# A change to a kernel

A Trainium2 kernel in raw Bass. Each change is traced through the code before it is run; then its result is given, and at the end why.

## The inputs

From the reference program:

~~~python
D_MODEL = 1024
BATCH = 1
SEQ = 1024
DEPTH = 1
DEC_BATCH = 8
DEC_SEQ = 8
PAST_LEN = 2048
PAGE_SIZE = 128
GLA_HEADS = 4
GLA_DK = 128
GLA_DV = 256
GLA_RANK = 16
GLA_TAU = 16.0
GLA_CHUNK = 64
SWA_HEADS = 16
SWA_KV_HEADS = 2
SWA_GROUP = SWA_HEADS // SWA_KV_HEADS
SWA_HEAD_DIM = 64
WINDOW = 128
SWA_BLOCK = WINDOW
PEER_HEADS = 8
PEER_NKEYS = 128
PEER_N_EXPERTS = PEER_NKEYS * PEER_NKEYS
PEER_QDIM = 256
PEER_HALF = PEER_QDIM // 2
PEER_TOPK = 16
PEER_BLOCK = 256
EPS = 1e-6
GLA_QK = GLA_HEADS * GLA_DK
GLA_V = GLA_HEADS * GLA_DV
SWA_Q = SWA_HEADS * SWA_HEAD_DIM
SWA_KV = SWA_KV_HEADS * SWA_HEAD_DIM
IN_SIZES = (GLA_QK, GLA_QK, GLA_V, GLA_V, GLA_RANK, SWA_Q, SWA_KV, SWA_KV, D_MODEL, D_MODEL)
IN_WIDTH = sum(IN_SIZES)
kernel_name = "gla_swa_sink_peer_hybrid_step"
_drawn_inputs = setup_inputs
def setup_inputs(seed: int = 0) -> dict:
    key = jax.random.key(seed)
    ks = jax.random.split(key, 24)
    f32 = jnp.float32
    nrm = lambda k, shp, s: jax.random.normal(k, shp, f32) * s
    win_buf = min(WINDOW, PAST_LEN)
    return {
        "x_prompt": nrm(ks[0], (BATCH, SEQ, D_MODEL), 1.0),
        "x_sample": nrm(ks[1], (DEC_BATCH, DEC_SEQ, D_MODEL), 1.0),
        "cache_win_k": nrm(ks[2], (DEPTH, DEC_BATCH, win_buf, SWA_KV_HEADS, SWA_HEAD_DIM), 1.0),
        "cache_win_v": nrm(ks[3], (DEPTH, DEC_BATCH, win_buf, SWA_KV_HEADS, SWA_HEAD_DIM), 1.0),
        "state_gla": nrm(ks[4], (DEPTH, DEC_BATCH, GLA_HEADS, GLA_DK, GLA_DV), 1.0),
        "norm_mix": 1.0 + nrm(ks[5], (DEPTH, D_MODEL), 0.02),
        "w_in": nrm(ks[6], (DEPTH, D_MODEL, IN_WIDTH), D_MODEL ** -0.5),
        "gla_w_decay": nrm(ks[7], (DEPTH, GLA_RANK, GLA_QK), GLA_RANK ** -0.5),
        "gla_b_decay": nrm(ks[8], (DEPTH, GLA_QK), 0.1),
        "gla_norm": 1.0 + nrm(ks[9], (DEPTH, GLA_DV), 0.02),
        "swa_sinks": nrm(ks[10], (DEPTH, SWA_HEADS), 0.5),
        "w_branch_a": nrm(ks[11], (DEPTH, GLA_V, D_MODEL), GLA_V ** -0.5),
        "w_branch_b": nrm(ks[12], (DEPTH, SWA_Q, D_MODEL), SWA_Q ** -0.5),
        "w_out": nrm(ks[13], (DEPTH, D_MODEL, D_MODEL), D_MODEL ** -0.5),
        "norm_ffn": 1.0 + nrm(ks[14], (DEPTH, D_MODEL), 0.02),
        "peer_w_q": nrm(ks[15], (DEPTH, D_MODEL, PEER_HEADS * PEER_QDIM), D_MODEL ** -0.5),
        "peer_keys1": nrm(ks[16], (DEPTH, PEER_HEADS, PEER_NKEYS, PEER_HALF), PEER_HALF ** -0.5),
        "peer_keys2": nrm(ks[17], (DEPTH, PEER_HEADS, PEER_NKEYS, PEER_HALF), PEER_HALF ** -0.5),
        "peer_u": nrm(ks[18], (DEPTH, PEER_N_EXPERTS, D_MODEL), D_MODEL ** -0.5),
        "peer_v": nrm(ks[19], (DEPTH, PEER_N_EXPERTS, D_MODEL), PEER_HEADS ** -0.5),
        "norm_final": 1.0 + nrm(ks[20], (D_MODEL,), 0.02),
    }
def setup_inputs(seed=0):
    import zlib
    import numpy as np
    out = dict(_drawn_inputs(seed))
    spreads = {}
    factors = {'gla_norm': 3.549, 'swa_sinks': 8.0, 'norm_final': 8.688, 'norm_ffn': 3.212}
    for name, (base, spread) in spreads.items():
        noise = np.random.default_rng([zlib.crc32(name.encode()), seed]).standard_normal(out[name].shape)
        drawn = base * np.exp(spread * noise) if base else spread * noise
        out[name] = __import__('jax').numpy.asarray(drawn.astype(out[name].dtype))
    for name, factor in factors.items():
        out[name] = (out[name] * factor).astype(out[name].dtype)
    return out
~~~

## The kernel

This version passes the check below. Parts that the changes do not touch are left out, as marked.

~~~python
import math
from contextlib import ExitStack
import concourse.bass as bass
from concourse import mybir
F32 = mybir.dt.float32
F32R = mybir.dt.float32r
U32 = mybir.dt.uint32
ALU = mybir.AluOpType
ACT = mybir.ActivationFunctionType
AX_X = mybir.AxisListType.X
P = 128
D = 1024
KT = D // P
SEQ = 1024
SEQS = 8
STEPS = 8
NSAMP = SEQS * STEPS
TOK = SEQ + NSAMP
TILES = SEQ // P
BANK = 512
GLA_HEADS, DK, DV, RANK = 4, 128, 256, 16
SUB = 16
# ... lines 23 to 25 left out
SWA_HEADS, KV_HEADS, HD, WINDOW = 16, 2, 64, 128
GROUP = SWA_HEADS // KV_HEADS
MASKED = -1e30
HEADS, NKEYS, HALF, TOPK = 8, 128, 128, 16
# ... lines 30 to 32 left out
def wait(eng, sem, value):
    if not isinstance(value, int) or value > 0:
        eng.wait_ge(sem, value)
class Chain:
    def __init__(self, eng, sem):
        self.eng, self.sem, self.n = eng, sem, 0
    def step(self, ins):
        ins.then_inc(self.sem, 1)
        self.n += 1
# ... lines 42 to 53 left out
WIDTH = 2 * P
SMALL = RANK + 2 * KV_HEADS * HD
KV = KV_HEADS * HD
LAST = TILES
# ... lines 58 to 66 left out
        self.first, self.count = first, count
# ... lines 68 to 71 left out
        self.tiles0 = before.tiles0 + before.count if before else 0
# ... lines 73 to 93 left out
    def at(self, x):
        return self.base + self.stretch * x
# ... lines 96 to 103 left out
def merged(*streams):
    waiting = []
    for n, stream in enumerate(streams):
        place = next(stream, None)
        if place is not None:
            waiting.append((place, n, stream))
    while waiting:
        first = min(waiting, key=lambda item: item[:2])
        waiting.remove(first)
        place = next(first[2], None)
        if place is not None:
            waiting.append((max(place, first[0]), first[1], first[2]))
GROUP_TILES = 3
FEED_TILES = ((0,), (1, 2), (3, 4, 5), (6, 7, 8))
MIX_PHASES = ((0, 1, 2), (3, 4, 5), (6, 7))
FEEDS = len(FEED_TILES)
# ... lines 120 to 130 left out
def layer_stage(nc, sem, i_, o_, z_tok, z_feat, z_kv, z_kT, z_b, oa_rows, ob_cols, h_rows, xn_rows, scores):
    QSCALE = DK ** -0.5
    U_RING, V_RING = 8, 8
# ... lines 134 to 137 left out
    with ExitStack() as ctx:
        def sb(name, shape, dt=F32):
            return ctx.enter_context(nc.sbuf_tensor(name, shape, dt))
        def pb(name, shape):
            return ctx.enter_context(nc.psum_tensor(name, shape, F32))
        ident = sb("ident", [P, P])
        iota16 = sb("iota16", [P, TOPK])
        keep = sb("keep", [P, 2, P])
        S = sb("S", [P, GLA_HEADS, DV])
# ... lines 147 to 161 left out
                r.stat = sb(tag + "stat", [P, n // P, 4])
# ... lines 163 to 173 left out
        u_ring = sb("e_u_rows", [P, U_RING, D])
# ... lines 175 to 197 left out
        stat = sb("e_stat", [P, 8])
# ... lines 199 to 211 left out
        A = shared(first_fill)
        xn = [xn0, sb("e_xn1", [P, D])]
# ... lines 214 to 220 left out
        def mix_fill(r, sb):
# ... lines 222 to 229 left out
            r.sq = sb("sq", [P, KT, P])
            r.kk = sb("kk", [P, KV_HEADS, 2, P])
            r.vv = sb("vv", [P, 2, KV])
            r.mask = sb("mask", [P, 2, 2 * P])
# ... lines 234 to 240 stand in the diff
            r.kp = sb("kp", [P, 2, P])
            r.kpT = sb("kpT", [P, 2, P])
            r.scm = sb("scm", [P, 2, P])
            r.s = sb("s", [P, SWA_HEADS, 2 * P])
            r.m = sb("m", [P, 4, SWA_HEADS])
            r.e_sum = sb("e_sum", [P, SWA_HEADS])
            r.pT = sb("pT", [P, 2, 4, P])
        def sample_fill(r, sb):
            N = NSAMP
# ... lines 250 to 281 left out
        def feed_fill(r, sb):
# ... lines 283 to 292 left out
            r.s_sb = sb("f_s_sb", [P, 2, GROUP_TILES, 2 * NKEYS])
            r.stat = sb("f_stat", [P, GROUP_TILES, 4])
# ... lines 295 to 303 stand in the diff
        early_ps = [o_ps[:, 0:BANK], o_ps[:, BANK:D], tr_bank[:, :]]
        late_ps = [X[:, 0:BANK], X[:, BANK:D], O[:, 0:BANK]]
        z_ps = [O[:, BANK:D], U[:, :]]
        t_ps = [bank.rearrange("p (k n) -> p k n", k=4) for bank in z_ps]
        w_ps = [X[:, 0:BANK], X[:, BANK:D]]
        q_ps = [O[:, 0:BANK], O[:, BANK:D]]
# ... lines 310 to 321 left out
        xl_ready = sem("j_xl_ready")
# ... lines 323 to 330 left out
        z_taken = sem("j_z_taken")
        abs_done = sem("j_abs")
# ... lines 333 to 338 stand in the diff
        vv_in = sem("m_vv_in")
        vgate_in = sem("m_vgate_in")
        gate_ready = sem("m_gate_ready")
        s_done = sem("m_s_done")
        s_taken = sem("m_s_taken")
# ... lines 344 to 348 left out
        pT_ready = sem("m_pT_ready")
# ... lines 350 to 352 left out
        sc_done = sem("m_sc_done")
        kpT_ready = sem("m_kpT_ready")
        scm_ready = sem("m_scm_ready")
        su_done = sem("m_su_done")
        S_ready = sem("m_S_ready")
        o_done = sem("m_o_done")
        m_sq = sem("m_sq")
        m_rt_in = sem("m_rt_in")
        m_rt = sem("m_rt")
        oa_ready = sem("m_oa_ready")
# ... lines 363 to 365 left out
        obT_ready = sem("m_obT_ready")
# ... lines 367 to 397 left out
        f_s_done = sem("f_s_done")
# ... lines 399 to 404 stand in the diff
        picked_ready = sem("e_picked_ready")
# ... lines 406 to 416 left out
        u_got = [sem(f"e_u_got{s}") for s in range(U_RING)]
        v_got = [sem(f"e_v_got{s}") for s in range(V_RING)]
        u_used = sem("e_u_used")
# ... lines 420 to 427 left out
        sstep = sem("s_vstep")
# ... lines 429 to 453 left out
        def norm_at(g, i):
            return wo_at(g, WO_PIECES - 1, i) + 8.0
        def q_at(g, h, half):
            return norm_at(g, size(g) - 1) + 11.5 + wide(g) * (2 * h + half)
# ... lines 458 to 461 left out
        mix_at, feed_at, spans = {}, {}, [Span(0, GROUP_TILES, None, 0.0, 1.0)]
        early = spans[0]
        place = max(early.decay_x + 52.0, early.item_x[early.items_until("sq") - 1] + 14.0)
# ... lines 465 to 470 left out
        place = feed_at[1][0] + (feed_us(1) + 6.0) * feed_at[1][1]
        for g in range(2, FEEDS):
            stretch = (1.05, 1.25)[g - 2]
            spans.append(Span(GROUP_TILES * (g - 1), GROUP_TILES, spans[-1], place, stretch))
            place = spans[-1].end() + 8.0
# ... lines 476 to 482 left out
            place = feed_at[g][0] + (feed_us(g) + 6.0) * stretch
        rooms += 2 * [project_room("jb_", BLOCK)]
        def feed(g, x):
            base, stretch = feed_at[g]
            return base + stretch * x
        def mix(t, x):
            base, stretch = mix_at[t]
            return base + stretch * x
        def sample(x):
            base, stretch = sample_at
            return base + stretch * x
# ... lines 494 to 505 left out
        def at(t, h=0, k=0.0):
            if t < LAST:
                return at_slot((t * HEADS + h) * TOPK + k)
            if t == LAST:
                return at_slot(LAST * P + (h * (TOPK // 2) + k) * 1.5)
            return at_slot(LAST * P + P * 0.75 + (h * TOPK + k) * 0.5)
# ... lines 512 to 517 left out
        def slots(t):
            return TOPK // 2 if t == LAST else TOPK
# ... lines 520 to 608 left out
        def decay_at(g, j):
            return g.at(g.decay_x + 10.0 * g.blocks * j)
# ... lines 611 to 766 left out
        def project_products(pe, g, r):
# ... lines 768 to 781 left out
            def rows(start, width):
# ... lines 783 to 813 left out
        def project_decay(pe, g, r):
            for j in range(GLA_HEADS):
                yield decay_at(g, j)
                pe.wait_ge(staged, g.item0 + g.count + 2 * g.blocks)
                pe.wait_ge(j_consts, 48 * (g.index + 1))
                pe.wait_ge(xl_ready, 2 * (g.tiles0 + g.count))
                for b in range(g.blocks):
                    done = GLA_HEADS * g.blocks0 + g.blocks * j + b
                    if j:
                        pe.wait_ge(z_taken, done - g.blocks + 1)
                    pe.matmul(z_ps[b][:, 0:BLOCK], r.w_decay[:, j * DK:(j + 1) * DK], r.low[:, b * BLOCK:(b + 1) * BLOCK],
                              start=True, stop=True).then_inc(z_done, 1)
        def load_gla(sp, t):
            s = t % 2
            wait(sp, su_done, GLA_HEADS * (t - 1))
            cols = slice(t * P, (t + 1) * P)
            for dst, src in ((M.b, z_b[:, :, cols]), (M.k, z_feat[4:8, :, cols]), (M.q, z_feat[0:4, :, cols])):
# ... lines 831 to 837 stand in the diff
                             z_kT[:, start_col:start_col + width].rearrange("(g d) n -> d g n", g=KV_HEADS)).then_inc(swa_in, 16)
# ... lines 839 to 875 left out
        def mix_out(sp, t):
            yield mix(t, 71.0)
            sp.wait_ge(oa_ready, t + 1)
            sp.dma_start(oa_rows[t], M.oa[:, :]).then_inc(oa_stored, 16)
            yield mix(t, 81.5)
            sp.wait_ge(obT_ready, 2 * (t + 1))
            sp.dma_start(ob_cols[t].rearrange("p (k n) -> p k n", k=KT), M.obT[:, t % GROUP_TILES, :, :]).then_inc(ob_stored, 16)
        def mix_copies(sp):
# ... lines 884 to 889 left out
                             z_kv[SEQ:TOK, new:new + KV].rearrange("(b s) c -> b s c", s=STEPS)).then_inc(out_copied, 16)
# ... lines 891 to 900 stand in the diff
            i, s = GLA_HEADS * t + h, t % 2
# ... lines 902 to 909 stand in the diff
            act.activation(M.qt[:, h % 2, :], M.qt[:, h % 2, :], ACT.Exp)
            act.activation(M.eb[:, h % 2, :], M.b[:, s, h, :], ACT.Exp)
            act.activation(M.kp[:, h % 2, :], M.b[:, s, h, :], ACT.Exp, bias=M.b[:, s, h, P - 1:P], scale=-1.0).then_inc(ex_done, 1)
        def norm_squares(act, r, t, n):
            for h in range(GLA_HEADS):
                if h == 0:
# ... lines 916 to 921 stand in the diff
        def mix_act(act, t):
# ... lines 923 to 925 left out
            for h in range(SWA_HEADS):
# ... lines 927 to 929 left out
                act.activation(M.s[:, h, :], M.s[:, h, :], ACT.Exp, bias=M.m[:, 1, h:h + 1], accum_out=M.e_sum[:, h:h + 1])
            act.activation(M.m[:, 2, :], M.m[:, 2, :], ACT.Exp).then_inc(e_done, 1)
            for h in range(GLA_HEADS):
# ... lines 933 to 939 stand in the diff
                if h == 1:
                    for k in range(SWA_HEADS):
                        yield mix(t, 51.0 + 0.1 * k)
                        if k == 0:
# ... lines 944 to 980 stand in the diff
            if kept(g):
                eng.wait_ge(oa_turned, 2 * t)
            else:
                eng.wait_ge(oa_stored, 16 * (i + 1))
        def exponents(dve, chain, t, h):
# ... lines 986 to 988 left out
            wait(dve, sc_done, i - 1)
# ... lines 990 to 993 left out
        def rescale(dve, chain, t, h):
# ... lines 995 to 999 left out
            wait(dve, o_done, i - 1)
            chain.step(dve.scalar_tensor_tensor(out=M.qt[:, h % 2, :], in0=M.qt[:, h % 2, :], scalar=EXP_CLAMP,
                                                in1=M.q[:, s, h, :], op0=ALU.min, op1=ALU.mult))
            chain.step(dve.tensor_tensor(M.qb[:, h % 2, :], M.q[:, s, h, :], M.eb[:, h % 2, :], ALU.mult))
            dve.tensor_tensor(M.kp[:, h % 2, :], M.k[:, s, h, :], M.kp[:, h % 2, :], ALU.mult).then_inc(kq_ready, 1)
# ... lines 1005 to 1011 stand in the diff
            dve.scalar_tensor_tensor(out=S[:, h, :], in0=S[:, h, :], scalar=M.eb[:, h % 2, P - 1:P],
                                     in1=update(h), op0=ALU.mult, op1=ALU.add).then_inc(S_ready, 1)
        def gate_of(r, t):
            return r.gate if t == TILES else hold[:, 1, t % GROUP_TILES, :]
        def gate_norm(dve, r, t, n):
# ... lines 1017 to 1021 left out
            dve.tensor_tensor(gate[0:n, :].rearrange("p (h e) -> p h e", h=GLA_HEADS),
# ... lines 1023 to 1029 stand in the diff
            chain.link(dve.reciprocal(r.stat[0:n, 3, :], r.stat[0:n, 2, :]))
# ... lines 1031 to 1037 stand in the diff
            last.then_inc(oa_ready, 1)
        def mix_dve(dve, chain, t):
            yield mix(t, 0.0)
            exponents(dve, chain, t, 0)
            if t == 0:
                dve.memset(M.kk[:, :, 0, :], 0.0).then_inc(zeroed, 1)
                dve.memset(M.vv[:, 0, :], 0.0).then_inc(zeroed, 1)
            yield mix(t, 2.6)
            exponents(dve, chain, t, 1)
            if mix_first(t):
# ... lines 1048 to 1065 stand in the diff
            rescale(dve, chain, t, 0)
            yield mix(t, 27.5)
# ... lines 1068 to 1100 left out
            yield mix(t, 66.0)
            norm_out(dve, chain, M, t, P)
# ... lines 1103 to 1126 stand in the diff
                yield mix(t, 4.5 + 2.2 * i)
                if i == 0:
                    if t == 0:
# ... lines 1130 to 1151 stand in the diff
                yield mix(t, (35.4, 43.2, 55.0, 61.2)[h])
                gla_update(pe, t, h)
            for i in range(SWA_HEADS // 2 + 1):
                yield mix(t, 64.0 + 1.8 * i)
                if i == 0:
# ... lines 1157 to 1166 stand in the diff
                    n = i - 1
                    pe.wait_ge(pT_ready, 8 * t + n + 1)
                    if n == 4:
                        pe.wait_ge(obT_ready, 2 * t + 1)
# ... lines 1171 to 1177 stand in the diff
                    elif n == 7:
                        last.then_inc(ob_done, 1)
        HEADS0, PAIRS0 = GLA_HEADS * TILES, 8 * TILES
# ... lines 1181 to 1186 left out
        def sample_loads(sp):
            r, cols = N_, slice(SEQ, TOK)
            yield sample(-4.0)
            sp.wait_ge(oa_stored, 16 * (TILES - FEED_TILES[KEPT][0]))
            sp.wait_ge(ob_stored, 16 * (TILES - FEED_TILES[KEPT][0]))
            sp.wait_ge(S_ready, HEADS0)
# ... lines 1193 to 1266 left out
        def sample_dve(dve, chain):
# ... lines 1268 to 1290 left out
            for h in range(GLA_HEADS):
# ... lines 1292 to 1303 left out
                if h == 2:
                    dve.wait_ge(n_ins, 16 * 11)
                    dve.tensor_copy(r.sq_seq[:, :, :, :], r.sq[:, :, :].rearrange("d h (b s) -> d b h s", s=STEPS)).then_inc(n_sq_ready, 1)
                if h == 3:
                    gate_norm(dve, r, TILES, N)
                for seq in range(SEQS):
                    yield sample(22.0 * h + 15.5 + 0.7 * seq)
                    if seq == 0:
                        dve.wait_ge(o_done, HEADS0 + h + 1)
                    dve.wait_ge(su_done, HEADS0 + SEQS * h + seq + 1)
                    dve.scalar_tensor_tensor(out=r.st[:, h % 2, seq, :], in0=r.st[:, h % 2, seq, :],
                                             scalar=r.last_e[:, h % 2, seq:seq + 1], in1=state_place(seq),
                                             op0=ALU.mult, op1=ALU.add).then_inc(S_ready, 1)
            yield sample(90.5)
            norm_mean(dve, r, TILES, N)
            yield sample(92.5)
            norm_out(dve, chain, r, TILES, N)
# ... lines 1321 to 1327 stand in the diff
            yield sample(101.3)
            chain.settle()
            chain.step(dve.tensor_scalar(r.m[:, 1, :], r.m[:, 0, :], -1.0, None, ALU.mult))
            dve.tensor_tensor(r.m[:, 2, :], r.sink[:, :].to_broadcast([P, SEQS]), r.m[:, 0, :], ALU.subtract).then_inc(neg_ready, 1)
            yield sample(107.5)
            dve.wait_ge(e_done, TILES + 1)
            chain.link(dve.tensor_tensor(r.m[:, 3, :], r.e_sum[:, :], r.m[:, 2, :], ALU.add))
            chain.link(dve.reciprocal(r.m[:, 3, :], r.m[:, 3, :]))
            dve.tensor_tensor(r.s[:, :, :], r.s[:, :, :], r.m[:, 3, :].unsqueeze(2).to_broadcast([P, SEQS, KEYS]),
                              ALU.mult).then_inc(p_ready, 1)
        def sample_pe(pe):
            r, N = N_, NSAMP
            for h in range(GLA_HEADS):
                vh = r.v[0:N, h * DV:(h + 1) * DV]
                yield sample(22.0 * h + 5.5)
                pe.wait_ge(kq_ready, HEADS0 + h + 1)
                if h:
                    pe.wait_ge(scm_ready, HEADS0 + h)
# ... lines 1346 to 1351 stand in the diff
                pe.wait_ge(scm_ready, HEADS0 + h + 1)
                pe.wait_ge(n_st_in, 16 * (h + 1))
                pe.matmul(O[0:N, h * DV:(h + 1) * DV], r.scm[:, :], vh, start=True, stop=False)
# ... lines 1355 to 1357 left out
                last.then_inc(o_done, 1)
                for seq in range(SEQS):
                    yield sample(22.0 * h + 14.7 + 0.7 * seq)
                    if h or seq >= 2:
                        pe.wait_ge(S_ready, HEADS0 + SEQS * h + seq - 1)
                    pe.matmul(state_place(seq), r.kpm[:, seq, :], vh, start=True, stop=True).then_inc(su_done, 1)
            yield sample(92.0)
            pe.wait_ge(S_ready, HEADS0 + SEQS * GLA_HEADS)
# ... lines 1366 to 1383 left out
            for seq in range(SEQS):
# ... lines 1385 to 1388 left out
                for g in range(KV_HEADS):
                    for j in range(2):
                        rows = lambda t: t[:, seq, g * HD:(g + 1) * HD].rearrange("k (h s) -> k h s", s=STEPS)[:, j:GROUP:2, :]
# ... lines 1392 to 1536 left out
        def feed_residual(dve, g):
            for c in range(WO_PIECES):
                for i in range(size(g)):
# ... lines 1540 to 1544 left out
                    cols = slice(c * WIDTH, (c + 1) * WIDTH)
                    dve.tensor_tensor(room(g).hs[:, i, cols], room(g).hs[:, i, cols], merge_ps(g)[item % 2][:, 0:WIDTH], ALU.add).then_inc(h_ready, 1)
        def feed_norm_dve(dve, chain, g):
            for i in range(size(g)):
# ... lines 1549 to 1557 left out
                dve.scalar_tensor_tensor(out=room(g).xn[:, n % 2, :], in0=room(g).hs[:, i, :], scalar=room(g).stat[:, i, 3:4],
                                         in1=room(g).g_ffn[:, :], op0=ALU.mult, op1=ALU.mult).then_inc(f_xn_ready, 1)
        def feed_turn(pe, g):
            for what in range(1 if kept(g) else 0, 2):
                for i in range(size(g)):
                    n, row = turns_before(g) + own_turns(g) * what + i, first_tile(g) + i
                    yield feed(g, norm_at(g, i) + 7.0 if what else oa_at(g, i))
                    if what:
                        pe.wait_ge(f_xn_ready, row + 1)
                        src = room(g).xn[:, row % 2, :]
# ... lines 1568 to 1573 stand in the diff
                            k = 4 * c + j
                            last = pe.transpose(query_ps(g)[c][:, j * P:(j + 1) * P], src[:, k * P:(k + 1) * P], ident[:, :])
# ... lines 1576 to 1638 left out
        def feed_scores(pe, g):
            for h in range(HEADS):
                for half in range(2):
# ... lines 1642 to 1646 left out
                    wait(pe, f_s_taken, n)
                    for i in range(size(g)):
                        last = pe.matmul(score_ps(g)[:, i, :], room(g).q_sb[:, half, i * P:(i + 1) * P], room(g).keys[:, 2 * h + half, :],
                                         start=True, stop=True)
# ... lines 1651 to 1656 stand in the diff
                g = feed_of(t)
                yield max(unit_at(2 * q - 4) + 2.0 if q >= 2 else 0.0, scored(g, h + 1))
# ... lines 1659 to 1663 left out
        def expert_rows(sp):
            for t in range(LAST + 1):
# ... lines 1666 to 1669 left out
                wait(sp, u_used, P * (t - 1))
                sp.dma_start(xn[t % 2][:, :], xn_rows[t * P:(t + 1) * P, :]).then_inc(xn_in[t % 2], 16)
# ... lines 1672 to 1684 left out
        def _(sp):
            streams = []
# ... lines 1687 to 1698 left out
        def _(pool):
# ... lines 1700 to 1710 left out
            def u_gather(t, h, k):
                count = P * t + h * slots(t) + k
# ... lines 1713 to 1716 left out
            def v_gather(t, i):
                count = P * t + i
# ... lines 1719 to 1746 left out
        def expert_act(act):
            for t in range(LAST + 1):
                lanes = tokens(t) // 32
                yield at(t, 6, 5.5 if t < LAST else 3.3)
                act.wait_ge(gate_in, t + 1)
                act.activation(gate[:, :, :], gate[:, :, :], ACT.Exp).then_inc(gate_exp, 1)
                yield at(t + 1, 0, 0.2)
                act.wait_ge(u_used, P * t + HEADS * slots(t))
                n = HEADS * slots(t)
                act.activation(dots[:, t % 2, 0:n], dots[:, t % 2, 0:n], ACT.Gelu).then_inc(gelu_done, 1)
                yield at(t + 1, 0, 3)
                act.wait_ge(w_turned, t + 1)
                act.activation(wT[:, 0:tokens(t)], tr[:, 1, 0:tokens(t)], ACT.Copy).then_inc(wT_ready, 1)
                for part in range(32 // LANE):
                    yield at(t + 1, 0, 3.2 + 2.6 * part) if part < 2 else v_at(t, lanes * LANE * (part - 1)) + 4.0 * SLOT_US
                    if part == 0:
                        act.wait_ge(wT_ready, t + 1)
                    if t == 0 and part == 0:
                        act.wait_ge(pstep, 3)
                    if part >= 2:
                        act.wait_ge(v_used, zero_used(t, part - 2))
                    elif t:
                        act.wait_ge(v_used, zero_used(t - 1, part + 2))
                    act.activation(zw[:, part % 2, 0:lanes, 31:31 + 32 * LANE:32],
                                   wT[:, 0:tokens(t)].rearrange("p (j c) -> p j c", c=32)[:, :, LANE * part:LANE * (part + 1)],
                                   ACT.Copy).then_inc(z_ready, 1)
        def finish_act(act):
            for t in range(LAST + 1):
                n = tokens(t)
                yield done_at(t) + 4.0
                act.wait_ge(y_sum, t + 1)
                wait(act, y_stored, 16 * t)
                act.activation(yo[0:n, :], hy[0:n, :], ACT.Square, accum_out=stat[0:n, 0:1]).then_inc(out_sq, 1)
                yield done_at(t) + 8.0
                act.wait_ge(out_ms, t + 1)
                act.activation(stat[0:n, 2:3], stat[0:n, 1:2], ACT.Sqrt).then_inc(out_rt, 1)
        @block.scalar
        def _(act):
            act.wait_ge(made, 5)
            streams = []
            for g, r in zip(spans, rooms):
                streams += [project_norm_act(act, g, r), project_turn_act(act, g, r), project_high(act, g, r),
                            project_take(act, g, r), project_decay_act(act, g, r)]
            streams += [mix_turn_act(act, t) for t in range(TILES) if kept(feed_of(t))]
# ... lines 1791 to 1797 stand in the diff
            rows = (A.s_sb[:, h, 0, :] if fresh else sc[:, q % 2, h % 2, :]).rearrange("p (s n) -> p s n", s=2)
            yield
            if fresh:
                dve.wait_ge(f_s_taken, 2 * (h + 1))
# ... lines 1802 to 1906 left out
        def expert_dve(dve, chain):
# ... lines 1908 to 1913 left out
            for t in range(LAST + 1):
                for h in range(HEADS):
# ... lines 1916 to 1919 left out
                    for k in range(slots(t)):
                        count = P * t + h * slots(t) + k
                        yield at(t, h, k)
                        if h == 0 and k == 0:
# ... lines 1924 to 1930 stand in the diff
                            next(picks, None)
                        if k % 2 and k > 1 - (t == LAST):
                            next(gating, None)
# ... lines 1934 to 1939 left out
        def finish_dve(dve, chain):
            for t in range(LAST + 1):
# ... lines 1942 to 1945 left out
                for c in range(2):
                    cols = slice(c * BANK, (c + 1) * BANK)
# ... lines 1948 to 1962 left out
        def _(dve):
            chain, side = Chain(dve, vstep), Chain(dve, sstep)
            dve.wait_ge(made, 5)
            streams = []
# ... lines 1967 to 1989 left out
        def expert_sums(pe):
            for t in range(LAST + 1):
                lanes = tokens(t) // 32
                for c in range(32):
# ... lines 1994 to 1999 left out
                    first, hot_col = P * t + lanes * c, 32 * at_c + 31 - c
                    for half in range(2):
                        cols = slice(half * BANK, (half + 1) * BANK)
# ... lines 2003 to 2023 left out
        def sem(name):
            if name not in named:
                named[name] = ctx.enter_context(nc.semaphore(name))
            return named[name]
# ... lines 2028 to 2051 left out
    gq, gk, gv, gg, glr, sq, sk, ga, gb = 0, 512, 1024, 2048, 3072, 3088, 4112, 4368, 5392
# ... lines 2053 to 2059 left out
    window = np.concatenate([np.where(key > token, 0.0, MASKED), np.where(key <= token, 0.0, MASKED)], 1)
    first = np.concatenate([np.full((P, P), MASKED), window[:, P:]], 1)
    step = np.arange(P)[:, None] % STEPS
    late = np.arange(WINDOW + STEPS)[None, :]
    samp = np.where((late > step) & (late <= WINDOW + step), 0.0, MASKED)
    row, col = np.arange(NSAMP)[:, None], np.arange(NSAMP)[None, :]
# ... lines 2066 to 2102 left out
~~~

## The check

Each version is built for the chip and then run in the instruction-level simulator with its race detector on. The run must end, and the outputs must be finite and agree with the reference within bounds. A version can fail by a data race, a semaphore race, a deadlock, NaN or inf, wrong values, a read of memory that it has not written, or a refusal by the build. The simulator fills memory that was never written with NaN and refuses most reads of bytes that still belong to an earlier tile. The race detector takes semaphore waits and drains, with what follows from them, as order. Queue order serves between TensorE's matmuls and transposes, except in the row-tile case below; on another engine it does not order a compute instruction's write after an earlier compute instruction's read, whatever the distance. It also counts as data races, when nothing orders them, two engines on one PSUM bank and 32-partition quadrant, reads included; two matmuls from different row tiles of one tiling mode into one bank and quadrant; and two Pool instructions in which different Q7 cores both read or both write the same 16 partitions, the cores being counted from each operand's start partition. A wait on an engine's compute instruction covers its earlier compute instructions. Most reads of SBUF or PSUM bytes last written under another tensor's name are refused, padding included.

## Change 1, to the kernel above

~~~diff
--- before.py
+++ after.py
@@ -234,7 +234,8 @@
             r.causal = sb("causal", [P, P])
             r.sinks = sb("sinks", [P, SWA_HEADS])
             r.rel = sb("rel", [P, 2, SUBS, P])
-            r.oa = r.rel[:, 0, :, :].rearrange("p j n -> p (j n)")
+            r.squares = sb("squares", [P, D], mybir.dt.bfloat16)
+            r.oa = sb("oa", [P, D])
             r.qt = sb("qt", [P, 2, P])
             r.qb = sb("qb", [P, 2, P])
             r.eb = sb("eb", [P, 2, P])
@@ -295,9 +296,9 @@
         M, N_ = shared(mix_fill), shared(sample_fill)
         F = shared(feed_fill)
         A.oaT, A.obT = M.oaT, M.obT
-        X = pb("X", [P, D])
-        O = pb("O", [P, D])
-        U = pb("U", [P, BANK])
+        stage_ps = pb("X", [P, 5 * BANK])
+        X, O, U = stage_ps[:, 0:D], stage_ps[:, D:2 * D], stage_ps[:, 2 * D:2 * D + BANK]
+        xn_ps = stage_ps[:, 3 * BANK:5 * BANK]
         o_ps = pb("e_o_ps", [P, D])
         tr_bank = pb("e_tr", [P, BANK])
         tr = tr_bank[:, 0:2 * P].rearrange("p (s n) -> p s n", s=2)
@@ -333,6 +334,7 @@
         b_ready = sem("j_b")
         b_stored = sem("j_b_stored")
         m_consts = sem("m_consts")
+        o_taken = sem("m_o_taken")
         zeroed = sem("m_zeroed")
         gla_in = [sem(f"m_gla_in{s}") for s in range(2)]
         swa_in = sem("m_swa_in")
@@ -399,6 +401,7 @@
         f_s_taken = sem("f_s_taken")
         s_stored = [sem(f"f_s_stored{s}") for s in range(2)]
         consts = sem("e_consts")
+        xn_put = sem("e_xn_put")
         sc_in = [sem(f"e_sc_in{s}") for s in range(2)]
         xn_in = [sem(f"e_xn_in{s}") for s in range(2)]
         hy_in = sem("e_hy_in")
@@ -831,7 +834,7 @@
                 sp.dma_start(dst[:, s, :, :], src.rearrange("h p n -> p h n")).then_inc(gla_in[s], 16)
         def load_swa(sp, t):
             old, start_col, width = (1, 0, P) if t == 0 else (0, t * P - P, 2 * P)
-            wait(sp, s_done, 8 * t)
+            wait(sp, s_done, SWA_HEADS * t)
             sp.dma_start(M.sq[:, :, :], z_feat[8:16, :, t * P:(t + 1) * P].rearrange("h p n -> p h n")).then_inc(swa_in, 16)
             for half in range(2):
                 sp.dma_start(M.kk[half * HD:(half + 1) * HD, :, :, :].rearrange("d g a n -> d g (a n)")[:, :, old * P:],
@@ -891,10 +894,19 @@
             yield mix(TILES - 1, 68.0)
             sp.wait_ge(S_ready, GLA_HEADS * TILES)
             sp.dma_start(o_["ps"].rearrange("h d e -> d h e"), S[:, :, :]).then_inc(out_copied, 16)
+        ps_a, ps_b, ps_c = X[:, 0:BANK], X[:, BANK:D], O[:, 0:BANK]
         def score_pair(i, j):
-            return (X, O)[i % 2][:, j * BANK:j * BANK + 2 * P]
+            return (ps_a, ps_b, ps_c)[(2 * i + j) % 3][:, 0:2 * P]
         def update(h):
-            return U[:, (h % 2) * DV:(h % 2 + 1) * DV]
+            return ps_b[:, 0:DV]
+        def score_of(h):
+            return ps_a[:, 0:P]
+        def kpT_of(h):
+            return ps_b[:, 0:P]
+        def out_of(h):
+            return ps_c[:, 0:DV]
+        def turn_ps(i):
+            return (ps_a, ps_c)[i % 2]
         def exp_at(h):
             return (4.0, 7.0, 39.5, 47.8)[h]
         def gla_exp(act, t, h):
@@ -902,8 +914,6 @@
             act.wait_ge(rel_ready, i + 1)
             wait(act, o_done, i - 1)
             wait(act, sc_done, i - 1)
-            if h == 0 and t:
-                oa_left(act, t)
             for j in range(SUBS):
                 ref = M.b[:, s, h, j * SUB + SUB // 2:j * SUB + SUB // 2 + 1]
                 act.activation(M.rel[:, h % 2, j, :], M.b[:, s, h, :], ACT.Exp, bias=ref, scale=-1.0)
@@ -916,6 +926,13 @@
                     act.wait_ge(o_done, GLA_HEADS * (t + 1))
                 act.activation(r.oa[0:n, h * DV:(h + 1) * DV], O[0:n, h * DV:(h + 1) * DV], ACT.Square,
                                accum_out=r.stat[0:n, 0, h:h + 1]).then_inc(m_sq, 1)
+        def out_take(act, t, h):
+            act.wait_ge(o_done, GLA_HEADS * t + h + 1)
+            cols = slice(h * DV, (h + 1) * DV)
+            if h == 0 and t:
+                oa_left(act, t)
+            act.activation(M.oa[:, cols], out_of(h), ACT.Copy)
+            act.activation(M.squares[:, cols], out_of(h), ACT.Square, accum_out=M.stat[:, 0, h:h + 1]).then_inc(o_taken, 1)
         def norm_root(act, r, t, n):
             act.wait_ge(m_rt_in, t + 1)
             act.activation(r.stat[0:n, 2, :], r.stat[0:n, 1, :], ACT.Sqrt).then_inc(m_rt, 1)
@@ -933,7 +950,9 @@
                 yield mix(t, (34.5, 42.3, 53.5, 60.0)[h])
                 act.wait_ge(sc_done, GLA_HEADS * t + h + 1)
                 wait(act, su_done, GLA_HEADS * t + h - 1)
-                act.activation(M.kpT[:, h % 2, :], X[:, BANK + h * P:BANK + (h + 1) * P], ACT.Copy).then_inc(kpT_ready, 1)
+                act.activation(M.kpT[:, h % 2, :], kpT_of(h), ACT.Copy).then_inc(kpT_ready, 1)
+                yield mix(t, (35.0, 43.0, 55.2, 61.4)[h])
+                out_take(act, t, h)
                 if h < 2:
                     yield mix(t, exp_at(h + 2))
                     gla_exp(act, t, h + 2)
@@ -944,37 +963,35 @@
                             act.wait_ge(r_ready, t + 1)
                         scaled = act.activation(M.s[:, k, :], M.s[:, k, :], ACT.Copy, scale=M.m[:, 3, k:k + 1])
                     scaled.then_inc(p_ready, 1)
-            yield mix(t, 62.5)
-            norm_squares(act, M, t, P)
             yield mix(t, 65.0)
             norm_root(act, M, t, P)
             for i in range(SWA_HEADS // 2):
                 yield mix(t, 66.5 + 1.8 * i)
                 act.wait_ge(pT_ps, 8 * t + i + 1)
-                act.activation(M.pT[:, i % 2, :, :], X[:, (i % 2) * BANK:(i % 2 + 1) * BANK].rearrange("p (a n) -> p a n", a=4),
-                               ACT.Copy).then_inc(pT_ready, 1)
+                act.activation(M.pT[:, i % 2, :, :], turn_ps(i).rearrange("p (a n) -> p a n", a=4), ACT.Copy).then_inc(pT_ready, 1)
                 if i in (4, 7):
                     half = i // 7
                     yield mix(t, 66.5 + 1.8 * i + (0.6, 2.2)[half])
                     act.wait_ge((ob_half, ob_done)[half], t + 1)
                     act.wait_ge(oa_ready, t + 1)
-                    act.activation(M.obT[:, t % GROUP_TILES, 4 * half:4 * half + 4, :], U[:, :].rearrange("p (k n) -> p k n", k=4),
+                    act.activation(M.obT[:, t % GROUP_TILES, 4 * half:4 * half + 4, :], ps_b.rearrange("p (k n) -> p k n", k=4),
                                    ACT.Copy).then_inc(obT_ready, 1)
         def mix_turn_act(act, t):
             g, i, cols = group_place(t)
             for c in range(2):
-                yield mix(t, 73.0 + 1.2 * c)
+                yield mix(t, 80.5 + 1.0 * c)
                 act.wait_ge(oa_turned, 2 * t + c + 1)
-                act.activation(M.oaT[:, t % GROUP_TILES, 4 * c:4 * c + 4, :], q_ps[c].rearrange("p (k n) -> p k n", k=4), ACT.Copy
+                act.activation(M.oaT[:, t % GROUP_TILES, 4 * c:4 * c + 4, :], turn_ps(c).rearrange("p (k n) -> p k n", k=4), ACT.Copy
                                ).then_inc(oa_taken, 1)
         def mix_turn(pe, t):
             g, i, cols = group_place(t)
-            yield mix(t, 71.2)
-            pe.wait_ge(oa_ready, t + 1)
             for c in range(2):
+                yield mix(t, 78.6 + 1.0 * c)
+                pe.wait_ge(oa_ready, t + 1)
+                pe.wait_ge(pT_ready, 8 * t + 7 + c)
                 for j in range(4):
                     k = 4 * c + j
-                    last = pe.transpose(q_ps[c][:, j * P:(j + 1) * P], M.oa[:, k * P:(k + 1) * P], ident[:, :])
+                    last = pe.transpose(turn_ps(c)[:, j * P:(j + 1) * P], M.oa[:, k * P:(k + 1) * P], ident[:, :])
                 last.then_inc(oa_turned, 1)
         def oa_left(eng, t):
             g, i, cols = group_place(t - 1)
@@ -1005,7 +1022,7 @@
         def masked(dve, t, h):
             i = GLA_HEADS * t + h
             dve.wait_ge(sc_done, i + 1)
-            dve.tensor_tensor(M.scm[:, h % 2, :], X[:, h * P:(h + 1) * P], M.causal[:, :], ALU.mult).then_inc(scm_ready, 1)
+            dve.tensor_tensor(M.scm[:, h % 2, :], score_of(h), M.causal[:, :], ALU.mult).then_inc(scm_ready, 1)
         def advance(dve, t, h):
             i = GLA_HEADS * t + h
             dve.wait_ge(su_done, i + 1)
@@ -1023,7 +1040,10 @@
                               gate[0:n, :].rearrange("p (h e) -> p h e", h=GLA_HEADS),
                               r.gn[0:n, :].unsqueeze(1).to_broadcast([n, GLA_HEADS, DV]), ALU.mult).then_inc(gate_ready, 1)
         def norm_mean(dve, r, t, n):
-            dve.wait_ge(m_sq, GLA_HEADS * (t + 1))
+            if t == TILES:
+                dve.wait_ge(m_sq, GLA_HEADS)
+            else:
+                dve.wait_ge(o_taken, GLA_HEADS * (t + 1))
             dve.tensor_scalar(r.stat[0:n, 1, :], r.stat[0:n, 0, :], 1.0 / DV, EPS, ALU.mult, ALU.add).then_inc(m_rt_in, 1)
         def norm_out(dve, chain, r, t, n):
             dve.wait_ge(m_rt, t + 1)
@@ -1031,7 +1051,7 @@
             dve.wait_ge(gate_ready, t + 1)
             for h in range(GLA_HEADS):
                 cols = slice(h * DV, (h + 1) * DV)
-                last = dve.scalar_tensor_tensor(out=r.oa[0:n, cols], in0=O[0:n, cols], scalar=r.stat[0:n, 3, h:h + 1],
+                last = dve.scalar_tensor_tensor(out=r.oa[0:n, cols], in0=(O if t == TILES else r.oa)[0:n, cols], scalar=r.stat[0:n, 3, h:h + 1],
                                                 in1=gate_of(r, t)[0:n, cols], op0=ALU.mult, op1=ALU.mult)
                 if h < GLA_HEADS - 1:
                     chain.step(last)
@@ -1048,18 +1068,15 @@
                 dve.wait_ge(m_consts, 64 * (mix_phase(t) + 1))
             for i in range(SWA_HEADS // 2):
                 yield mix(t, 6.0 + 2.2 * i)
-                dve.wait_ge(s_done, 8 * t + i + 1)
                 if i == 0:
                     chain.settle()
                 for j in range(2):
                     h = 2 * i + j
-                    last = dve.tensor_tensor_reduce(M.s[:, h, :], score_pair(i, j), M.mask[:, 0 if t == 0 else 1, :],
-                                                    HD ** -0.5, M.sinks[:, h:h + 1], ALU.add, ALU.max, M.m[:, 0, h:h + 1])
-                    if j == 0:
-                        chain.step(last)
-                last.then_inc(s_taken, 1)
+                    dve.wait_ge(s_done, SWA_HEADS * t + h + 1)
+                    dve.tensor_tensor_reduce(M.s[:, h, :], score_pair(i, j), M.mask[:, 0 if t == 0 else 1, :],
+                                                    HD ** -0.5, M.sinks[:, h:h + 1], ALU.add, ALU.max, M.m[:, 0, h:h + 1]).then_inc(s_taken, 1)
             yield mix(t, 24.5)
-            dve.wait_ge(s_taken, 8 * (t + 1))
+            dve.wait_ge(s_taken, SWA_HEADS * (t + 1))
             chain.step(dve.tensor_scalar(M.m[:, 1, :], M.m[:, 0, :], -1.0, None, ALU.mult))
             dve.tensor_tensor(M.m[:, 2, :], M.sinks[:, :], M.m[:, 0, :], ALU.subtract).then_inc(neg_ready, 1)
             yield mix(t, 25.0)
@@ -1103,24 +1120,28 @@
         def gla_scores(pe, t, h):
             i = GLA_HEADS * t + h
             pe.wait_ge(kq_ready, i + 1)
+            if h:
+                pe.wait_ge(scm_ready, i)
             for j in range(SUBS):
-                pe.matmul(X[:, h * P + j * SUB:h * P + (j + 1) * SUB], M.rel[:, h % 2, j, :],
+                pe.matmul(score_of(h)[:, j * SUB:(j + 1) * SUB], M.rel[:, h % 2, j, :],
                           M.qt[:, h % 2, j * SUB:(j + 1) * SUB], start=True, stop=True)
-            pe.transpose(X[:, BANK + h * P:BANK + (h + 1) * P], M.kp[:, h % 2, :], ident[:, :]).then_inc(sc_done, 1)
+            if h:
+                pe.wait_ge(S_ready, i)
+            pe.transpose(kpT_of(h), M.kp[:, h % 2, :], ident[:, :]).then_inc(sc_done, 1)
         def gla_out(pe, t, h):
             i = GLA_HEADS * t + h
             vh = hold[:, 0, t % GROUP_TILES, h * DV:(h + 1) * DV]
             pe.wait_ge(scm_ready, i + 1)
             wait(pe, S_ready, i - GLA_HEADS + 1)
-            pe.matmul(O[:, h * DV:(h + 1) * DV], M.scm[:, h % 2, :], vh, start=True, stop=False)
-            pe.matmul(O[:, h * DV:(h + 1) * DV], M.qb[:, h % 2, :], S[:, h, :], start=False, stop=True).then_inc(o_done, 1)
+            if h:
+                pe.wait_ge(o_taken, i)
+            pe.matmul(out_of(h), M.scm[:, h % 2, :], vh, start=True, stop=False)
+            pe.matmul(out_of(h), M.qb[:, h % 2, :], S[:, h, :], start=False, stop=True).then_inc(o_done, 1)
         def gla_update(pe, t, h):
             i = GLA_HEADS * t + h
             pe.wait_ge(kpT_ready, i + 1)
             pe.wait_ge(o_done, i + 1)
             wait(pe, S_ready, i)
-            if h == 0:
-                wait(pe, obT_ready, 2 * t)
             pe.matmul(update(h), M.kpT[:, h % 2, :], hold[:, 0, t % GROUP_TILES, h * DV:(h + 1) * DV], start=True, stop=True).then_inc(su_done, 1)
         def mix_pe(pe, t):
             for i in range(SWA_HEADS // 2):
@@ -1130,22 +1151,22 @@
                         pe.wait_ge(zeroed, 2)
                     pe.wait_ge(swa_in, 48 * (t + 1))
                     wait(pe, pT_ready, 8 * t)
-                    wait(pe, oa_ready, t)
+                    wait(pe, obT_ready, 2 * t)
                     if t and kept(feed_of(t - 1)):
                         pe.wait_ge(oa_taken, 2 * t)
-                wait(pe, s_taken, 8 * t + i - 1)
                 for j in range(2):
                     half = j * HD
-                    last = pe.matmul(score_pair(i, j), M.sq[half:half + HD, i, :],
+                    if 2 * i + j >= 3:
+                        pe.wait_ge(s_taken, SWA_HEADS * t + 2 * i + j - 2)
+                    pe.matmul(score_pair(i, j), M.sq[half:half + HD, i, :],
                                      M.kk[half:half + HD, 2 * i // GROUP, :, :].rearrange("d a n -> d (a n)"),
-                                     start=True, stop=True)
-                last.then_inc(s_done, 1)
+                                     start=True, stop=True).then_inc(s_done, 1)
             for h in range(GLA_HEADS):
                 yield mix(t, (28.0, 36.8, 45.0, 56.6)[h])
                 if h == 0:
                     pe.wait_ge(gla_in[t % 2], 48 * (t // 2 + 1))
                     pe.wait_ge(staged, held_by(t, "v"))
-                    pe.wait_ge(s_taken, 8 * (t + 1))
+                    pe.wait_ge(s_taken, SWA_HEADS * (t + 1))
                 gla_scores(pe, t, h)
                 yield mix(t, (32.0, 41.0, 53.4, 59.6)[h])
                 gla_out(pe, t, h)
@@ -1157,10 +1178,11 @@
                     pe.wait_ge(p_ready, t + 1)
                     pe.wait_ge(vv_in, 16 * (t + 1))
                     pe.wait_ge(S_ready, GLA_HEADS * (t + 1))
+                    pe.wait_ge(o_taken, GLA_HEADS * (t + 1))
                 if i < SWA_HEADS // 2:
                     wait(pe, pT_ready, 8 * t + i - 1)
                     for j in range(4):
-                        last = pe.transpose(X[:, (i % 2) * BANK + j * P:(i % 2) * BANK + (j + 1) * P],
+                        last = pe.transpose(turn_ps(i)[:, j * P:(j + 1) * P],
                                             M.s[:, 2 * i + j // 2, (j % 2) * P:(j % 2 + 1) * P], ident[:, :])
                     last.then_inc(pT_ps, 1)
                 if i:
@@ -1171,7 +1193,7 @@
                     g = 2 * n // GROUP
                     for j in range(2):
                         for a in range(2):
-                            last = pe.matmul(U[j * HD:(j + 1) * HD, (n % 4) * P:(n % 4 + 1) * P], M.vv[:, a, g * HD:(g + 1) * HD],
+                            last = pe.matmul(ps_b[j * HD:(j + 1) * HD, (n % 4) * P:(n % 4 + 1) * P], M.vv[:, a, g * HD:(g + 1) * HD],
                                              M.pT[:, n % 2, 2 * j + a, :], start=(a == 0), stop=(a == 1))
                     if n == 3:
                         last.then_inc(ob_half, 1)
@@ -1321,7 +1343,7 @@
             for seq in range(SEQS):
                 yield sample(97.0 + 0.5 * seq)
                 if seq == 0:
-                    dve.wait_ge(s_done, PAIRS0 + 1)
+                    dve.wait_ge(s_done, SWA_HEADS * TILES + 1)
                 tensor, at_col = score_place(seq)
                 chain.step(dve.tensor_tensor_reduce(r.s[:, seq, :], tensor[:, at_col:at_col + KEYS], r.mask[:, :], HD ** -0.5,
                                                     r.sink[:, :], ALU.add, ALU.max, r.m[:, 0, seq:seq + 1]))
@@ -1346,6 +1368,7 @@
                     pe.wait_ge(S_ready, HEADS0 + SEQS * h)
                 else:
                     pe.wait_ge(n_gla_ins, 16 * 7)
+                    pe.wait_ge(u_used, row_last[1])
                 pe.matmul(X[0:N, 0:N], r.kt[:, h % 2, :], r.qt[:, h % 2, :], start=True, stop=True)
                 pe.transpose(X[0:N, BANK:BANK + P], r.kp[:, h % 2, :], ident[:, :]).then_inc(sc_done, 1)
                 yield sample(22.0 * h + 11.0)
@@ -1568,6 +1591,8 @@
                     else:
                         pe.wait_ge(oa_in[i % 2], 16 * (i // 2 + 1))
                         src = room(g).xn[:, i % 2, :]
+                    if g == 2 and what and i == 0:
+                        pe.wait_ge(u_used, row_last[0])
                     for c in range(2):
                         wait(pe, f_turn_taken, 2 * (n - 1) + c + 1)
                         for j in range(4):
@@ -1651,6 +1676,34 @@
                     last.then_inc(f_s_done, 1)
         def unit_at(u):
             return at(u // HEADS, u % HEADS)
+        def row_windows():
+            last = spans[-1]
+            return ((decay_at(spans[1], GLA_HEADS - 1) + 14.0, feed(2, norm_at(2, 0)) - 8.0),
+                    (decay_at(last, GLA_HEADS - 1) + 14.0, sample(5.5) - 8.0),
+                    (feed(FEEDS - 1, q_at(FEEDS - 1, HEADS, 0)) + 14.0, None))
+        def window_of(place):
+            return next((n for n, (first, end) in enumerate(row_windows()) if place >= first and (end is None or place < end)), None)
+        row_moves, row_move_of, row_last = [], {}, {}
+        for t in range(LAST + 1):
+            for n in range(HEADS * slots(t)):
+                place, count = at(t, n // slots(t), n % slots(t)), P * t + n
+                window = window_of(place)
+                if window is not None:
+                    if not row_moves or row_moves[-1][:2] != (window, t):
+                        row_moves.append((window, t, place, max(row_last.values(), default=0)))
+                    row_move_of[count] = len(row_moves)
+                    row_last[window] = count + 1
+        def rows_move(act):
+            for n, (window, t, place, used) in enumerate(row_moves):
+                yield place - 3.0
+                act.wait_ge(xn_in[t % 2], 16 * (t // 2 + 1))
+                wait(act, u_used, used)
+                if window < 2:
+                    act.wait_ge(z_taken, GLA_HEADS * (window + 2))
+                    act.wait_ge(xl_ready, 2 * (spans[window + 1].tiles0 + spans[window + 1].count))
+                else:
+                    act.wait_ge(f_s_taken, 2 * HEADS * FEEDS)
+                act.activation(xn_ps, xn[t % 2][:, :], ACT.Copy).then_inc(xn_put, 1)
         def score_loads(sp):
             for q in range(1, HEADS * (LAST + 1) // 2):
                 t, h = divmod(2 * q, HEADS)
@@ -1791,7 +1844,7 @@
             streams += [mix_act(act, t) for t in range(TILES)] + [sample_act(act)]
             for g in range(FEEDS):
                 streams += [feed_turn_act(act, g), feed_norm_act(act, g), feed_query_act(act, g), feed_score_act(act, g)]
-            merged(*streams, expert_act(act), finish_act(act))
+            merged(*streams, rows_move(act), expert_act(act), finish_act(act))
         def select(dve, chain, t, h):
             q, b = (HEADS * t + h) // 2, t % 2
             fresh = q == 0
@@ -1924,7 +1977,11 @@
                             dve.wait_ge(xn_in[t % 2], 16 * (t // 2 + 1))
                             wait(dve, gelu_done, t - 1)
                         dve.wait_ge(u_got[count % U_RING], 16 * (count // U_RING + 1))
-                        dve.tensor_tensor_reduce(u_ring[:, count % U_RING, :], u_ring[:, count % U_RING, :], xn[t % 2][:, :],
+                        move = row_move_of.get(count)
+                        if move is not None and row_move_of.get(count - 1) != move:
+                            dve.wait_ge(xn_put, move)
+                        rows = xn[t % 2][:, :] if move is None else xn_ps
+                        dve.tensor_tensor_reduce(u_ring[:, count % U_RING, :], u_ring[:, count % U_RING, :], rows,
                                                  1.0, 0.0, ALU.mult, ALU.add,
                                                  dots[:, t % 2, h * slots(t) + k:h * slots(t) + k + 1]).then_inc(u_used, 1)
                         for _ in range(per):
~~~

### Trace

1. The hunks, in order.
- `r.oa` stops aliasing `r.rel` and becomes its own [P, D] F32; a bf16 `r.squares` is added.
- X, O, U become slices of one five-bank tensor. `xn_ps` is its banks 3 and 4, which are O's second bank plus U, the same bytes as `z_ps`.
- Semaphores `o_taken` and `xn_put` are new; `s_done`/`s_taken` go from 8 to 16 per tile.
- Prompt mixing is confined to `ps_a` (bank 0), `ps_b` (bank 1) and `ps_c` (bank 2).
- `out_take` copies and squares each head; `oa_left` moves into it; `norm_mean` and `norm_out` follow.
- `mix_turn` goes to 78.6 and `mix_turn_act` to 80.5.
- PE waits change in scores, GLA and value products.
- `rows_move` copies xn rows to `xn_ps` in three windows, and `expert_dve` reads them there.
- PE waits `row_last[0]` in feed 2 and `row_last[1]` in the sample.

2. Space and legality. PSUM is 5 + 2 (`o_ps`) + 1 (`tr_bank`) = 8 banks, exactly full as before. SBUF grows in `mix_fill` by 4096 + 2048 bytes per partition. The other contents of the shared region are left out, so no total can be formed. The ACT copy into `xn_ps` writes fp32, which the Trainium skill's PSUM page allows; it covers two banks, 1024 elements, under the 4K limit given for ScalarE. The DVE reduction then has one PSUM input, `rows`, with `u_ring` in SBUF, so the limit of one PSUM tensor input holds. `squares` is bf16 but in SBUF, and its `accum_out` is the F32 stat.

3. Attention scores. Score k uses bank k%3. At k=3 of tile 0 PE waits `s_taken` 1, the read of k=0; at k=8 it waits 6, the read of k=5; at k=15 it waits 13, the read of k=12. k=0 uses partitions 0-63 and k=3 uses 64-127: do two row tiles meet in one bank? The same wait orders them, since DVE took k=0 only after its `s_done`. DVE waits 16t+h+1 per head, matching one increment per matmul. The removed `chain.step` on the reductions is replaced by the wait for `s_taken` 16(t+1) before `M.m` is read. Sample's threshold becomes 129, after 128 prompt increments.

4. Entry of tile t+1. The banks hold tile t's pT turns (`ps_a`, `ps_c`), obT (`ps_b`) and oaT turns. PE waits `pT_ready` 8(t+1), `obT_ready` 2(t+1) and, for kept groups, `oa_taken` 2(t+1) before k=0. All three banks are covered. The removed `oa_ready` wait protected O from `norm_out`; that now reads SBUF.

5. GLA, head 0 then 1. Head 0 starts after `s_taken` 16(t+1), so all three banks are free. Scores go to `ps_a`, kp's transpose to `ps_b`, `sc_done`. ACT copies kpT. `gla_out` writes `ps_c`; `gla_update` waits `kpT_ready` i+1 before overwriting `ps_b`. For head 1, `ps_a` waits `scm_ready` i (masked read of head 0), `ps_b` waits `S_ready` i (advance of head 0), and `ps_c` waits `o_taken` i. Head 3 is the same with i=4t+3.
Can these waits circle? Head 1's scores need advance(0), which needs update(0), issued at 35.4 before 36.8. DVE must place advance(0) before masked(1); those lines are left out.

6. `out_take`. Copy and Square both read `ps_c`; the Square increments `o_taken`, and a wait on it covers the earlier Copy. Tile t+1 writes `oa` after `oa_left`, with the previous `norm_out` covered because ACT waited `oa_ready` t+1 at i=4. `squares` is rewritten by ACT only after `m_rt_in`, itself after `o_taken` 4(t+1). `norm_out` rewrites `oa` in place, element for element, and reads what ACT wrote under the same name. For the sample it still reads O, and `m_sq` now counts 4 there, with the prompt's increments removed.

7. Turns. At i=0 PE waits `S_ready` and `o_taken` 4(t+1), which clear the three banks. i=2 waits `pT_ready` 8t+1, the copy of i=0 out of `ps_a`. `ob` pieces in `ps_b` wait `obT_ready` 2t+1 at n=4. `mix_turn` c=0 writes `ps_a` after `pT_ready` 8t+7 (i=6), c=1 writes `ps_c` after 8t+8 (i=7). Its places 78.6 and 79.6 follow the last value product at 78.4. Could tile t+1's score wait for `oa_taken` be queued first? Only with a tile pitch under 75.1; that pitch is left out.

8. The windows. Window 0 opens 14 after span 1's last decay place. ACT waits `z_taken` 8 and `xl_ready` for spans 0 and 1, the last readers of `z_ps`, taking one block per span (block counts are left out). Mixing no longer touches banks 3 and 4. Feed 2's first norm turn writes O's second bank through `query_ps` and waits `u_used` row_last[0], so all moved rows have been read. Window 1 uses 12 and is closed by the sample's `u_used` row_last[1] before its matmuls. Window 2 needs `f_s_taken` 2·8·4 = 64, every feed score taken. `merge_ps` and `query_ps` per feed are left out, so a feed 2 product in bank 3 before its norm cannot be excluded there.

9. Moves. A new move starts whenever (window, t) changes. It waits `xn_in[t % 2]` 16(t//2+1), then `u_used` up to the last earlier moved row, closing the write-after-read on `xn_ps`. DVE waits `xn_put` = move number at the first row; later rows follow it in the same queue. Does the reload of `xn[t%2]` overtake ACT's read? Tile t+2's DMA waits `u_used` 128(t+1), which includes rows that waited for that copy.

10. Queue order of a move. ACT places it at `place - 3.0`, yet at a tile change inside a window it waits for the row just before `place`. A DVE instruction queued before that row and waiting on an ACT instruction queued after the move would close a cycle. `norm_root` at 65.0 and `norm_out` at 66.0 are such a close pair: it needs 65.0 to fall after place−3 and 66.0 before the last row. That is a narrow coincidence, and `at_slot` and `mix_at` are left out, so it stays a possibility. In the third window the mixing and feed-score streams are over.

11. Sample entry. X's second bank now carries tile 7's obT copy. Sample PE waits `n_gla_ins` 112, DMAs that SP issues after `ob_stored`, hence after that ACT copy; bank 1 is clear.

12. Weighing. Every printed reuse of the three mixing banks meets a matching wait. The riskiest new access is ACT's write of `xn_ps` over `z_ps`, closed by `act.wait_ge(z_taken, GLA_HEADS * (window + 2))` and, going out, by the two `u_used` waits on PE. The remaining risk ranks as a queue-order deadlock at a move first, then space. The forecast is a pass.

Verdict before the run: it passes the check (chance of passing: 66 in 100).

### Result

The version passed the check. It also gave the right result on a Trainium2 chip.

## Why change 1 passed

A near version failed with a data race:

~~~text
PsumBankConflict: PSUM bank conflict (core 0): PE WRITE(X) and the earlier DVE READ(X) both use PSUM bank 0, partitions 0-31, and nothing orders them: the earlier instruction is DVE instruction #108 and engine PE is only synchronized with DVE instructions through #107.
[cut]
~~~

From that version to this one (the hunks that bear on the fault; 7 others are left out):

~~~diff
--- before.py
+++ after.py
@@ -897,13 +897,13 @@
         ps_a, ps_b, ps_c = X[:, 0:BANK], X[:, BANK:D], O[:, 0:BANK]
         def score_pair(i, j):
-            return (ps_a, ps_b)[j][:, (i % 2) * 2 * P:(i % 2 + 1) * 2 * P]
+            return (ps_a, ps_b, ps_c)[(2 * i + j) % 3][:, 0:2 * P]
         def update(h):
-            return ps_b[:, (h % 2) * DV:(h % 2 + 1) * DV]
+            return ps_b[:, 0:DV]
         def score_of(h):
-            return ps_a[:, (h % 2) * P:(h % 2 + 1) * P]
+            return ps_a[:, 0:P]
         def kpT_of(h):
-            return ps_a[:, (2 + h % 2) * P:(3 + h % 2) * P]
+            return ps_b[:, 0:P]
         def out_of(h):
-            return ps_c[:, (h % 2) * DV:(h % 2 + 1) * DV]
+            return ps_c[:, 0:DV]
         def turn_ps(i):
             return (ps_a, ps_c)[i % 2]
@@ -1071,16 +1069,13 @@
             for i in range(SWA_HEADS // 2):
                 yield mix(t, 6.0 + 2.2 * i)
-                dve.wait_ge(s_done, 8 * t + i + 1)
                 if i == 0:
                     chain.settle()
                 for j in range(2):
                     h = 2 * i + j
-                    last = dve.tensor_tensor_reduce(M.s[:, h, :], score_pair(i, j), M.mask[:, 0 if t == 0 else 1, :],
-                                                    HD ** -0.5, M.sinks[:, h:h + 1], ALU.add, ALU.max, M.m[:, 0, h:h + 1])
-                    if j == 0:
-                        chain.step(last)
-                last.then_inc(s_taken, 1)
+                    dve.wait_ge(s_done, SWA_HEADS * t + h + 1)
+                    dve.tensor_tensor_reduce(M.s[:, h, :], score_pair(i, j), M.mask[:, 0 if t == 0 else 1, :],
+                                                    HD ** -0.5, M.sinks[:, h:h + 1], ALU.add, ALU.max, M.m[:, 0, h:h + 1]).then_inc(s_taken, 1)
             yield mix(t, 24.5)
-            dve.wait_ge(s_taken, 8 * (t + 1))
+            dve.wait_ge(s_taken, SWA_HEADS * (t + 1))
             chain.step(dve.tensor_scalar(M.m[:, 1, :], M.m[:, 0, :], -1.0, None, ALU.mult))
             dve.tensor_tensor(M.m[:, 2, :], M.sinks[:, :], M.m[:, 0, :], ALU.subtract).then_inc(neg_ready, 1)
@@ -1159,11 +1155,11 @@
                     if t and kept(feed_of(t - 1)):
                         pe.wait_ge(oa_taken, 2 * t)
-                wait(pe, s_taken, 8 * t + i - 1)
                 for j in range(2):
                     half = j * HD
-                    last = pe.matmul(score_pair(i, j), M.sq[half:half + HD, i, :],
+                    if 2 * i + j >= 3:
+                        pe.wait_ge(s_taken, SWA_HEADS * t + 2 * i + j - 2)
+                    pe.matmul(score_pair(i, j), M.sq[half:half + HD, i, :],
                                      M.kk[half:half + HD, 2 * i // GROUP, :, :].rearrange("d a n -> d (a n)"),
-                                     start=True, stop=True)
-                last.then_inc(s_done, 1)
+                                     start=True, stop=True).then_inc(s_done, 1)
             for h in range(GLA_HEADS):
                 yield mix(t, (28.0, 36.8, 45.0, 56.6)[h])
~~~

The easiest place to break is PSUM bank reuse, now that scores, GLA and turns share three banks. The rule comes from the check and is stated in the message: PE and another engine on one bank and partition quadrant need an order, whatever the columns. The Trainium skill's PSUM page also says to guard by bank, not by address.

In the passing version score k = 2i+j uses bank k % 3, and `pe.wait_ge(s_taken, SWA_HEADS * t + 2 * i + j - 2)` waits for exactly the read of score k-3, the bank's previous user. Each DVE reduction increments `s_taken` itself.

The near version put score j of every pair in `(ps_a, ps_b)[j]`, at alternating columns of one bank. Its `wait(pe, s_taken, 8 * t + i - 1)` covered only pair i-2, and `s_taken` rose on the j=1 read. PE could therefore write bank 0 for pair i while DVE still read bank 0 for pair i-1. The message fits: PE is synchronized only through #107, and #108 is likely pair i-1's j=0 read.

The wait `8 * t + i - 1` was sound in the earlier kernel, where `(X, O)[i % 2]` and `j * BANK` gave adjacent pairs different banks.

GLA's single slot per bank is closed similarly by `scm_ready`, `S_ready` and `o_taken`, each at i.

The trace in hindsight. Step 3 decided it: the waits of 1, 6 and 13 at k = 3, 8 and 15 recount correctly as the reads of k = 0, 5 and 12. Step 5 did the same for the GLA banks.



Steps 2, 5, 7, 8, 10 and 11 rested partly on left-out lines: the SBUF total, the DVE order of advance and masked, the tile pitch, `query_ps` and `merge_ps`, `at_slot` and `mix_at`, and the sample loads. The pass settles the SBUF space in step 2 and, for this build, the possible deadlocks of steps 5, 7 and 10 and the bank-3 doubt of step 8.

To carry over. When PSUM tiles are packed into fewer banks, recount each wait against the previous reader of the whole bank, since alternating columns inside one bank give no separation between PE and another engine.
